# A change to a kernel

A Trainium2 kernel in raw Bass. Each change is traced through the code before it is run; then its result is given, and at the end why.

## The inputs

From the reference program:

~~~python
D_MODEL = 1024
BATCH = 1
SEQ = 256
DEPTH = 1
CHUNK = 64
D_MIX = 2 * D_MODEL
SSD_WIDTH = D_MIX // 2
SSD_HEAD_DIM = 64
SSD_HEADS = SSD_WIDTH // SSD_HEAD_DIM
SSD_GROUPS = 2
SSD_HPG = SSD_HEADS // SSD_GROUPS
SSD_STATE = 128
SSD_CONV = 4
SSD_CONV_CH = SSD_WIDTH + 2 * SSD_GROUPS * SSD_STATE
SC_WIDTH = D_MIX - SSD_WIDTH
SC_GROUP_DIM = 64
SC_GROUPS = SC_WIDTH // SC_GROUP_DIM
SC_CONV = 3
IN_COLS = SSD_WIDTH + SSD_CONV_CH + SSD_HEADS + 3 * SC_WIDTH
N_EXPERT_GROUPS = 4
EXPERTS_PER_GROUP = 8
N_EXPERTS = N_EXPERT_GROUPS * EXPERTS_PER_GROUP
TOP_K_IN_GROUP = 2
D_FF_EXPERT = D_MODEL // 2
EXPERT_BLOCK = 128
EPS = 1e-6
DEPTH_2 = 4
N_MIXERS = 3
N_FOX_LAYERS = (DEPTH_2 + 2) // 3
N_GLA_LAYERS = (DEPTH_2 + 1) // 3
N_GDN_LAYERS = DEPTH_2 // 3
RMS_EPS = 1e-6
FOX_HEADS = 8
FOX_HEAD_DIM = D_MODEL // FOX_HEADS
FOX_WIDTH = FOX_HEADS * FOX_HEAD_DIM
FOX_BLOCK = 128
FOX_FGATE_BIAS = 3.0
FOX_IN_DIM = 4 * FOX_WIDTH + FOX_HEADS
GLA_HEADS = 4
GLA_RANK = 16
def setup_inputs(seed=0):
    out = dict(first_inputs(seed))
    for name, value in second_inputs(seed + 1).items():
        if name != "x":
            out[name + "_2"] = value
    return out
def setup_inputs(seed=0):
    import zlib
    import numpy as np
    out = dict(_drawn_inputs(seed))
    spreads = {}
    factors = {'fox_q_gain_2': 8.0, 'fox_k_gain_2': 8.0, 'gla_o_gain_2': 4.555, 'gdn_o_gain_2': 5.685}
    for name, (base, spread) in spreads.items():
        noise = np.random.default_rng([zlib.crc32(name.encode()), seed]).standard_normal(out[name].shape)
        drawn = base * np.exp(spread * noise) if base else spread * noise
        out[name] = jnp.asarray(drawn.astype(out[name].dtype))
    for name, factor in factors.items():
        out[name] = (out[name] * factor).astype(out[name].dtype)
    return out
~~~

## The kernel

This version passes the check below. Parts that the changes do not touch are left out, as marked.

~~~python
from contextlib import ExitStack
import concourse.bass as bass
from concourse import mybir
F32 = mybir.dt.float32
F32R = mybir.dt.float32r
I32 = mybir.dt.int32
ALU = mybir.AluOpType
ACT = mybir.ActivationFunctionType
AX = mybir.AxisListType
P = 128
T = 256
NT = T // P
D = 1024
KD = D // P
BLK = 512
EPS = 1e-6
RSQRT_SEED = 1597463007.0
SLOTS = 4
SLOT = KD * BLK
UNITS = 4
UNIT = SLOT // UNITS
PARTS = 3
# ... lines 23 to 27 left out
NG, EPG = 4, 8
NE = NG * EPG
QUAD = 4
CAP = P // QUAD
NQ = NE // QUAD
# ... lines 33 to 38 stand in the diff
VEC_B = [("norm_w", 32), ("gdn_conv_w", 64)]
NA = sum(n for _, n in VEC_A)
NB = sum(n for _, n in VEC_B)
VCOL = {}
for _tab, _start in ((VEC_A, 0), (VEC_B, P)):
    for _name, _n in _tab:
        VCOL[_name] = _start
        _start += _n
# ... lines 47 to 53 left out
PROJ_BASE, _n = {}, 0
for _l in LAYERS:
    PROJ_BASE[_l] = _n
    _n += 2 * PROJ_BLOCKS[_l]
OUT_GROUPS = {_l: 2 if _l == "ssd" else 1 for _l in LAYERS}
UNIT_BASE, PAIR_BASE, _n, _m = {}, {}, 0, 0
for _l in LAYERS:
    UNIT_BASE[_l] = _n
    UNIT_BASE[_l + "_out"] = _n + UNITS * PROJ_BLOCKS[_l]
    _n += UNITS * (PROJ_BLOCKS[_l] + 2 * OUT_GROUPS[_l])
    PAIR_BASE[_l] = _m
    _m += 4 * OUT_GROUPS[_l]
RING_BASE, _n = {}, 0
for _l in LAYERS:
    RING_BASE[_l] = _n
    _n += PROJ_BLOCKS[_l]
    RING_BASE[_l + "_out"] = _n
# ... lines 71 to 77 stand in the diff
    ROWN[_name] = (len(ROWN), _n, _tiles)
    _n += _tiles
SOFT_USE = {"ssd": 1, "fox0": 2, "gdn": 3, "fox1": 4}
ROW_USE = {"ssd": 1, "fox0": 2, "gdn": 3, "fox1": 4}
SHARE = {"ssd": 4, "gla": 2}
SPREAD_BASE, SPREAD_END, _n = {}, [], 0
for _name in ROWN:
    SPREAD_BASE[_name] = _n
    _, _before, _tiles = ROWN[_name]
    for _i in range(_tiles // 2 // SHARE.get(_name, 1)):
        SPREAD_END.append(_before // 2 + (_i + 1) * SHARE.get(_name, 1))
        _n += 1
# ... lines 90 to 92 left out
X_BEFORE = {"moe": 4, "fox0": 6, "gla": 10, "gdn": 14, "fox1": 18, "end": 22}
NORMS = ["ssd", "moe", "fox0", "gla", "gdn", "fox1"]
SPLIT_NORMS = [_n for _n in NORMS if _n != "moe"]
SQS = ["ssd", "moe", "final", "fox0", "gla", "gdn", "fox1"]
HALVED = ("moe", "gla", "gdn", "fox1")
SQ_BEFORE, _n = {}, 0
for _name in SQS:
    SQ_BEFORE[_name] = _n
    _n += 4 if _name in HALVED else 2
def build(nc, x_in, norm_mix, w_in, ssd_conv_w, ssd_conv_b, dt_bias, a_log, d_skip, ssd_norm, sc_conv_w,
# ... lines 103 to 105 left out
    ctx = ExitStack()
    with ctx:
        def sb(name, shape, dt=F32):
            return ctx.enter_context(nc.sbuf_tensor(name, shape, dt))
        def sem(name):
            return ctx.enter_context(nc.semaphore(name))
        ring = sb("ring", [P, SLOTS, SLOT])
# ... lines 113 to 120 stand in the diff
        onehot = sb("onehot", [P, 32])
        colsel64 = sb("colsel64", [P, 8, 16])
        ident = sb("ident", [P, P])
        ones = sb("ones", [P, P])
        qgain = sb("qgain", [P, 1])
        upper = sb("upper", [P, P])
        supper = sb("supper", [P, P])
        slower = sb("slower", [P, P])
        upper64 = sb("upper64", [P, P])
        negmask = sb("negmask", [P, 2, P])
        iota_i = sb("iota_i", [P, CAP], I32)
        iota = sb("iota", [P, CAP])
        vec = sb("vec", [P, 2 * P])
        ss = sb("ss", [P, 12])
        w_dt = sb("w_dt", [P, KD, SSD_H])
        w_f = sb("w_f", [P, 2, KD, FOX_H])
        w_low = sb("w_low", [P, KD, 16])
        w_ab = sb("w_ab", [P, KD, 16])
        w_rt = sb("w_rt", [P, KD, NG + NE])
        w_gup = sb("w_gup", [16, BLK])
        g_ffn = sb("g_ffn", [P, KD // 2, 2])
        cols = sb("cols", [16, 8])
        ncols = sb("ncols", [16, 2])
        dsk = sb("dsk", [P, 8])
        heads = sb("heads", [P, 3, 2 * 16])
        rows = sb("rows", [16, 4, T])
        tok = sb("tok", [P, 8, 16])
        count_i = sb("count_i", [1, 1], I32)
        bank = [ctx.enter_context(nc.psum_tensor(f"bank{i}", [P, 512], F32)) for i in range(8)]
        cmf = cm[:].rearrange("p a b -> p (a b)")
        hnTf = hnT[:].rearrange("p a b -> p (a b)")
        def tiles(a, n, inner=T):
            return cmf[:, a * T:(a + n) * T].rearrange("p (n i) -> p n i", i=inner)
        def b2(i):
            return bank[i][:].rearrange("p (a b) -> p a b", b=T)
# ... lines 156 to 162 stand in the diff
            "ss_ready", "xn_ready", "turned", "hnT_act", "hnT_dve", "x_ready", "gained",
            "hnT_high", "hnT_own", "hnT_split", "high_ready", "low_ready", "unit_done", "proj_copied", "small_done",
            "sq_ready", "sq_summed", "rownorm_ready", "spread_done", "spread_used",
            "out_high", "out_low",
            "lin_ready", "tanh_ready", "z_tanh", "z_ready",
# ... lines 168 to 170 left out
            "rt_done", "rt_arg", "rt_exp", "rt_mask", "rt_rank", "rt_passes", "moe_sel", "moe_sg", "moe_gath", "moe_xg", "moe_tanh",
            "moe_h", "moe_gt", "moe_gtc", "moe_ht", "moe_htc", "moe_ya", "moe_yd", "moe_scat", "moe_acc", "moe_done",
            "fox_s", "fox_l", "fox_e", "fox_p", "fox_t", "fox_tc", "fox_o", "fox_oc",
            "gla_low", "gla_gate", "gla_arg", "gla_ln", "gla_dec", "gla_exp", "gla_qk", "gla_at", "gla_atc", "gla_kt",
            "gla_ktc", "gla_st", "gla_stc", "gla_o", "gla_oc",
            "gdn_row_free", "gdn_beta_exp", "gdn_last", "gdn_col_arg", "gdn_col_exp", "gdn_conv_done", "gdn_qk_ready",
            "gdn_xt", "gdn_xtc", "gdn_kt", "gdn_ktc", "gdn_bc", "gdn_arg", "gdn_exp", "gdn_x", "gdn_turned", "gdn_q_ready",
            "gdn_qt_ready", "gdn_power", "gdn_r", "gdn_r_ready", "gdn_uw", "gdn_u_ready", "gdn_w_ready", "gdn_s",
            "gdn_s_ready", "gdn_ws", "gdn_new", "gdn_o", "gdn_oc",
        )}
        ready = [sem(f"slot_ready{i}") for i in range(SLOTS)]
        ov_ready, ov_used = sem("ov_ready"), sem("ov_used")
        earlier = sb("earlier", [P, 8, 8])
        def column(r, R):
            return onehot[:, 15 - r:15 - r + R]
        def row_of(r, R, n=P):
            return ident[0:R, r:r + 1].to_broadcast([R, n])
        def tf(a, n):
            return cmf[:, a * T:(a + n) * T]
        used_floats = [0]
        def view(*shape):
            size = 1
            for k in shape:
# ... lines 194 to 196 left out
            if len(shape) == 2:
                return a.rearrange("p (a b) -> p a b", a=shape[0])
            return a
        m_xg, m_S, m_SG, m_gt = view(KD, P), view(NT, P), view(NT, P), view(T)
        m_tanh, m_silu, m_h, m_ht, m_y = view(FF), view(FF), view(FF), view(FF), view(2, BLK)
# ... lines 202 to 204 left out
        r_mask, r_gate, r_pm, r_pass = view(NT, NE), view(NT, NE + QUAD), view(NT, NE + QUAD), view(2, 16)
        r_prod = view(NT * NG * EPG).rearrange("p (t g e) -> p t g e", t=NT, g=NG)
        assert used_floats[0] <= 40 * T
# ... lines 208 to 216 left out
        sqf = sq[:].rearrange("p a b c -> p (a b c)")
        g_Q, g_QT, g_R, g_dt = ([a[:, i * 512:(i + 1) * 512] for a in (hnTf, sqf)] for i in range(4))
# ... lines 219 to 225 left out
        g_kbg, g_kdec = tf(32, 4), tf(36, 4)
        def slot_value(n):
            return 32 * (n // SLOTS + 1)
        def released(n):
            for l in LAYERS:
# ... lines 231 to 237 stand in the diff
                if 0 <= i < PROJ_BLOCKS[l] + 2 * OUT_GROUPS[l]:
                    n = RING_BASE[l] + i
                    w = ring[:, n % SLOTS, :].rearrange("p (c n) -> p c n", n=BLK)
                    if i < PROJ_BLOCKS[l] and KINDS[l][i] == "channels":
                        return n, w[:, :, m * P:(m + 1) * P], P
                    return n, w[:, 2 * m:2 * m + 2, :], BLK
        def part(x, u, width):
            return x[:, u % PARTS, :].rearrange("p (c n) -> p c n", n=width)
        def bank_units(layer, b):
            if KINDS[layer][b // 2] == "channels":
                return UNIT_BASE[layer] + 2 * b + 2
            return UNIT_BASE[layer] + UNITS * (b // 2 + 1)
        def block_halves(w, col):
            v = w[:, col:col + BLK].rearrange("(c p) n -> p c n", p=P)
            return [v[:, 0:4, :], v[:, 4:8, :]]
        up_v = [w.rearrange("(q j) (b p r) f -> q b p j (r f)", j=QUAD, p=P, r=2) for w in (w_gate, w_up)]
# ... lines 254 to 265 stand in the diff
                   [SSD_W + SSD_XBC + SSD_H + BLK * i for i in range(2)] +
                   [BLK * i for i in range(2)],
            "fox0": [BLK * i for i in range(8)], "fox1": [BLK * i for i in range(8)],
            "gla": [BLK * i for i in range(6)],
            "gdn": [BLK * i for i in range(6)],
# ... lines 271 to 273 left out
        block = ctx.enter_context(nc.Block())
        @block.sync
        def _(sp):
# ... lines 277 to 285 left out
            assert len(late) == N_LATE
            def load_small(loads, done):
                for dst, src in loads:
                    sp.dma_start(dst, src, allow_slow_non_contiguous=True).then_inc(done, 16)
            for t in range(NT):
                sp.dma_start(x_res[:, t, :], x_in[0, t * P:(t + 1) * P, :]).then_inc(s["x_loaded"], 16)
            def put(n, halves):
                i = n % SLOTS
                if n >= SLOTS:
                    sp.wait_ge(*released(n - SLOTS))
                for dst, src in halves:
                    sp.dma_start(dst, src).then_inc(ready[i], 16)
            def put_block(n, w, col):
                halves = block_halves(w, col)
                put(n, [(slot_half(n % SLOTS, h).rearrange("p (c n) -> p c n", c=4), halves[h]) for h in (0, 1)])
            for l in LAYERS:
                for i, col in enumerate(col_of[l]):
                    if l == "ssd" and i == SLOTS + 2:
                        load_small(late, s["late_loaded"])
                    put_block(RING_BASE[l] + i, w_of[l], col)
                groups = wo_of[l].shape[0] // D
                for i in range(2 * groups):
# ... lines 308 to 322 stand in the diff
                    with sp.If(passes > 1):
                        sp.wait_ge(s["ring_used"], NQ * MOE_STEPS)
# ... lines 325 to 331 stand in the diff
            for k in range(4):
                n, t = k // 2, k % 2
                sp.wait_ge(s["x_ready"], X_BEFORE["end"] - 3 + k)
                c = slice(n * BLK, (n + 1) * BLK)
                sp.dma_start(out[0, t * P:(t + 1) * P, c], x_res[:, t, c]).then_inc(s["out_stored"], 16)
            sp.wait_ge(s["out_stored"], 16 * 4)
        @block.gpsimd
        def _(pool):
# ... lines 340 to 345 left out
            link(nc.gpsimd.affine_select(out=ident[:], in_=ident[:], compare_op=ALU.not_equal, fill=1.0, base=0,
# ... lines 347 to 352 left out
            link(nc.gpsimd.iota(iota_i[:], pattern=[[1, CAP]], base=0, channel_multiplier=0))
            link(nc.gpsimd.tensor_copy(iota[:], iota_i[:]))
            def select(a, op, fill, base, pattern, cmul):
                link(nc.gpsimd.affine_select(out=a, in_=a, compare_op=op, fill=fill, base=base,
# ... lines 357 to 369 left out
        def _(act):
# ... lines 371 to 381 left out
            for tab, dst in zip((VEC_A, VEC_B), staged):
                at = 0
                for name, k in tab:
                    src = srcs[name]
                    flat = src.rearrange("a b c -> (a b c)") if len(src.shape) == 3 else src.rearrange("a b -> (a b)")
                    act.dma_start(dst[at:at + k, :], flat.rearrange("(r p) -> r p", p=P)).then_inc(s["vec_loaded"], 16)
# ... lines 388 to 391 left out
            def half_sum(name, n):
                for t in range(NT):
                    act.wait_ge(s["x_ready"], X_BEFORE[name] - 3 + 2 * n + t)
                    c = slice(n * BLK, (n + 1) * BLK)
# ... lines 396 to 398 left out
            def high(end):
                for u in range(n_high[0], end):
                    n, w, width = unit_of(u)
                    act.wait_ge(ready[n % SLOTS], slot_value(n))
                    if u >= PARTS:
                        act.wait_ge(s["unit_done"], u - PARTS + 1)
                    af(part(w_h, u, width), w, ACT.Copy).then_inc(s["high_ready"], 1)
                n_high[0] = max(n_high[0], end)
            def layer_start(name):
                if name == "ssd":
                    act.wait_ge(s["x_loaded"], 16 * NT)
                    square_sum(name)
                elif name == "fox0":
                    for t in range(NT):
                        act.wait_ge(s["gained"], t + 1)
                        af(sqf[:, t * D:(t + 1) * D], vtm[:, t, :], ACT.Square, accum_out=ss[:, 8 + t:9 + t]).then_inc(s["ss_ready"], 1)
                else:
                    half_sum(name, 0)
                    if name != "moe":
                        high(UNIT_BASE[name] + 2)
                    half_sum(name, 1)
                if name not in ("ssd", "moe"):
                    high(UNIT_BASE[name] + 3)
            def out_high(name, pair, src, n=1):
                k = 2 * (pair % 4)
                if pair >= 4:
                    act.wait_ge(s["unit_done"], UNIT_BASE[name + "_out"] + UNITS + pair % 4 + 1)
                af(hnT_h[:, k:k + 2 * n, :], src, ACT.Copy).then_inc(s["out_high"], n)
            def norm_copies(u, col, split=True):
                for b in (0, 2):
                    act.wait_ge(s["turned"], 4 * u + b + 1)
                    for j in (0, 1):
                        i = af(hnT[:, 2 * b + j, :], b2(4 if b and not split else 6)[:, j, :], ACT.Copy,
                               scale=vec[:, col + 2 * b + j:col + 2 * b + j + 1])
                    i.then_inc(s["hnT_act"], 1)
                    if split:
                        act.wait_ge(s["hnT_act"], 2 * u + b // 2 + 1)
                        af(hnT_h[:, 2 * b:2 * b + 2, :], hnT[:, 2 * b:2 * b + 2, :], ACT.Copy).then_inc(s["hnT_high"], 1)
            def copy_bank(layer, b, dst, scale=1.0):
                g = PROJ_BASE[layer] + b
                done = bank_units(layer, b)
                high(min(done + PARTS, UNIT_BASE[layer + "_out"] + PARTS))
                act.wait_ge(s["unit_done"], done)
# ... lines 442 to 444 left out
            def squares(name, k, src):
                _, before, _ = ROWN[name]
                g = before // 4 + k
                if g >= 2:
                    act.wait_ge(s["sq_summed"], g - 1)
                af(sq[:, g % 2].rearrange("p a b -> p (a b)"), src, ACT.Square).then_inc(s["sq_ready"], 1)
            def silu_z(li, z0, summed):
                act.wait_ge(s["sq_summed"], summed)
                for b in (0, 1):
                    af(sq[:, b].rearrange("p a b -> p (a b)"), cmf[:, (z0 + 4 * b) * T:(z0 + 4 * b + 4) * T],
                       ACT.Tanh).then_inc(s["z_tanh"], 1)
            def softplus_row(k, src, dst, parts):
                act.wait_ge(s["row_arg"], k)
                link(af(dst[0:parts], src[0:parts], ACT.Exp, scale=-1.0))
                af(dst[0:parts], dst[0:parts], ACT.Ln, bias=1.0).then_inc(s["row_ln"], 1)
# ... lines 460 to 469 left out
            assert len(early) == N_EARLY
            for dst, src in early:
                act.dma_start(dst, src, allow_slow_non_contiguous=True).then_inc(s["small_loaded"], 16)
            act.wait_ge(s["vec_ready"], 1)
            norm_copies(0, VCOL["norm_mix"])
            high(PARTS)
            act.wait_ge(s["small_loaded"], 16 * N_EARLY)
            af(ncols[0:16, 0:1], cols[0:16, 0:1], ACT.Exp)
            af(ncols[0:8, 1:2], cols[0:8, 4:5], ACT.Exp).then_inc(s["cols_ready"], 1)
            def ssd_tanh(b):
                if b in SSD_TANH_AFTER:
                    act.wait_ge(s["lin_ready"], SSD_TANH_AFTER.index(b) + 1)
                    af(vtm[:, 1, :], vtm[:, 0, :], ACT.Tanh).then_inc(s["tanh_ready"], 1)
# ... lines 483 to 501 left out
            for i in range(8):
                c, hq = i // 4, i % 4
                act.wait_ge(s["ssd_seg"], i + 1)
                m = hnTf[:, (i % 2) * 512:(i % 2) * 512 + 512]
                if c == 1:
                    ce = hnTf[:, 1024 + (i % 2) * 512:1536 + (i % 2) * 512]
# ... lines 508 to 523 left out
            act.dma_start(cmf[:, 40 * T:44 * T], final_norm.rearrange("(a d) -> a d", a=1).to_broadcast([P, D]))\
               .then_inc(s["fnorm_loaded"], 16)
# ... lines 526 to 531 left out
            def act_quad(it, used, base):
                act.wait_ge(used, base + STEPS_UP - 1)
# ... lines 534 to 538 left out
                act.wait_ge(used, base + MOE_STEPS)
# ... lines 540 to 588 left out
            def gla():
# ... lines 590 to 597 left out
                for b in range(4):
                    copy_bank("gla", 4 + b, vtm[:, b % 2, (b // 2) * BLK:(b // 2 + 1) * BLK])
                    if b:
                        act.wait_ge(s["gla_dec"], 1)
                        dst, src, scale = ((20, 16, 1.0), (24, 16, -1.0), (28, 28, 1.0))[b - 1]
                        af(tf(dst, 4), tf(src, 4), ACT.Exp, scale=scale / 16).then_inc(s["gla_exp"], 1)
# ... lines 604 to 619 left out
            def gdn():
# ... lines 621 to 625 left out
                for b in range(12):
                    copy_bank("gdn", b, tf(2 * b, 2), 0.5 if b >= 8 else 1.0)
                    if b in GDN_TANH_AFTER:
                        k = GDN_TANH_AFTER.index(b)
                        act.wait_ge(s["lin_ready"], 3 + k + 1)
                        af(vtm[:, 1, :], vtm[:, 0, :], ACT.Tanh).then_inc(s["tanh_ready"], 1)
# ... lines 632 to 670 left out
        def _(dve):
# ... lines 672 to 735 left out
            def norm(name, col):
                u = NORMS.index(name)
                token_scale(name)
                for t in range(NT):
                    src = vtm if name == "fox0" else x_res
                    v.tensor_scalar(hn[:, t, :], src[:, t, :], ss[:, 4 + t:5 + t], None,
                                    ALU.mult).then_inc(s["xn_ready"], 1)
                for b in (1, 3):
# ... lines 744 to 750 left out
                    v.tensor_copy(hnT_h[:, 2 * b:2 * b + 2, :], hnT[:, 2 * b:2 * b + 2, :]).then_inc(s["hnT_own"], 1)
# ... lines 752 to 756 left out
            def row_roots(name, R, scale):
                r, before, n = ROWN[name]
                dve.wait_ge(s["sq_summed"], (before + n) // 4)
# ... lines 760 to 779 left out
            def add_projection(li):
                done = UNIT_BASE[LAYERS[li] + "_out"] + 2 * UNITS * (OUT_GROUPS[LAYERS[li]] - 1)
                following = ["moe", "gla", "gdn", "fox1", None][li]
                for k in range(4):
# ... lines 784 to 788 left out
                    dve.wait_ge(s["unit_done"], done + UNITS * (n + 1))
# ... lines 790 to 815 left out
            def conv_silu(k, t0, weights, stride, bias, done, units, turned):
                lin = [vtm[:, 0, i * T:(i + 1) * T] for i in range(4)]
                conv([cm[:, t0 + i, :] for i in range(4)], lin, weights, stride, 4, bias, units).then_inc(s["lin_ready"], 1)
# ... lines 819 to 930 left out
            def ssd_out(i, spread):
# ... lines 932 to 936 left out
            dve.wait_ge(s["rt_done"], 1)
# ... lines 938 to 995 left out
            def dve_quad(q, it, g, used, base):
# ... lines 997 to 1008 left out
                dve.wait_ge(used, base + STEPS_UP)
# ... lines 1010 to 1012 left out
            def dve_quad_end(it, used, base):
                dve.wait_ge(used, base + MOE_STEPS)
# ... lines 1015 to 1042 left out
            dve.wait_ge(s["fnorm_loaded"], 16)
            for t in range(NT):
                v.tensor_tensor(vtm[:, t, :], x_res[:, t, :], tf(40, 4), ALU.mult).then_inc(s["gained"], 1)
            token_scale("final")
            dve.wait_ge(s["gained"], NT)
            for t in range(NT):
                v.tensor_scalar(x_res[:, t, :], vtm[:, t, :], ss[:, 4 + t:5 + t], None, ALU.mult).then_inc(s["x_ready"], 1)
            dve.wait_ge(s["x_ready"], X_BEFORE["fox0"])
            def fox(occ, li, name):
# ... lines 1052 to 1075 left out
                def logits(h):
                    dve.wait_ge(s["fox_s"], occ * FOX_H + h + 1)
                    src = bank[f_banks[h % 3]]
# ... lines 1079 to 1296 left out
        def _(pe):
# ... lines 1298 to 1329 left out
            def project(name, first, end):
                for i in range(first, end):
                    kind = KINDS[name][i]
                    for m in range(UNITS):
                        u, g = UNIT_BASE[name] + UNITS * i + m, PROJ_BASE[name] + 2 * i
# ... lines 1335 to 1339 left out
                        if kind == "channels":
                            wh, wl = part(w_h, u, P), part(w_l, u, P)
                            for k in range(KD):
                                x = products(b2((g + m // 2) % 4)[:, m % 2, :], (wh[:, k, :], wl[:, k, :]),
                                             (hnT_h[:, k, :], hnT_l[:, k, :]), k == 0, k == KD - 1)
                        else:
                            wh, wl = part(w_h, u, BLK), part(w_l, u, BLK)
                            for t in range(NT):
                                for j in (0, 1):
                                    k, tt = 2 * m + j, slice(t * P, (t + 1) * P)
                                    x = products(bank[(g + t) % 4][:], (hnT_h[:, k, tt], hnT_l[:, k, tt]),
                                                 (wh[:, j, :], wl[:, j, :]), k == 0, k == KD - 1)
                        x.then_inc(s["unit_done"], 1)
            def sum_squares(name, R, pick, batches=None):
                _, before, n = ROWN[name]
                for i in range(n):
# ... lines 1356 to 1360 left out
                    for t in range(NT):
                        x = mm(bank[SUM_BANK][:, t * R:(t + 1) * R], sq[:, g % 2, i % 4, t * P:(t + 1) * P], pick(i),
                               start=(i == 0 and t == 0), stop=(i == n - 1 and t == NT - 1), skip_group_check=True)
                    if i % 4 == 3:
                        x.then_inc(s["sq_summed"], 1)
# ... lines 1366 to 1381 left out
            def out_projection(name, groups=None):
                for g in (range(OUT_GROUPS[name]) if groups is None else groups):
                    for n in (0, 1):
                        if name == "ssd" and g == 0 and n == 1:
                            pe.wait_ge(s["ssd_yready"], 1)
                        for m in range(UNITS):
                            u = UNIT_BASE[name + "_out"] + UNITS * (2 * g + n) + m
# ... lines 1389 to 1391 left out
                            wh, wl = part(w_h, u, BLK), part(w_l, u, BLK)
                            for t in range(NT):
                                for j in (0, 1):
                                    k, tt = 2 * m + j, slice(t * P, (t + 1) * P)
                                    x = products(bank[t + 2 * n][:], (hnT_h[:, k, tt], hnT_l[:, k, tt]),
                                                 (wh[:, j, :], wl[:, j, :]), g == 0 and k == 0,
                                                 g == OUT_GROUPS[name] - 1 and k == KD - 1)
                            x.then_inc(s["unit_done"], 1)
            pe.wait_ge(s["ident_ready"], 1)
            pe.wait_ge(s["vec_loaded"], 16 * (len(VEC_A) + len(VEC_B)))
            tr(bank[5][:, 0:NA], cm[0:NA, 0, 0:P], ident[0:NA, 0:NA]).then_inc(s["vec_turned"], 1)
            tr(bank[5][:, P:P + NB], cm[0:NB, 1, 0:P], ident[0:NB, 0:NB]).then_inc(s["vec_turned"], 1)
# ... lines 1404 to 1408 left out
            pe.wait_ge(s["small_loaded"], 16 * N_EARLY)
# ... lines 1410 to 1420 left out
            for k in range(4):
# ... lines 1422 to 1424 left out
                for j in range(4):
                    x = tr(b4(k % 2)[:, j, :], cm[:, 8 + 4 * hf + j, c * P:(c + 1) * P], ident[:])
# ... lines 1427 to 1430 left out
            for g in range(2):
                tr(b4(3)[:, g, :], cm[:, 16 + g, 0:P], ident[:])
            mm(bank[3][:, 2 * P:2 * P + 16], row_of(P - 1, P), tok[:, 0, :], start=True, stop=True)
            for j in range(4):
                c, g = j // 2, j % 2
                x = mm(b4(2)[:, j, :], cm[:, 16 + g, c * P:(c + 1) * P], cm[:, 18 + g, c * P:(c + 1) * P], start=True, stop=True)
# ... lines 1437 to 1440 left out
            for g in range(2):
                x = mm(bank[6 + g][:], tiles(30, 1, P)[:, g, :], hn[:, 0, g * BLK:(g + 1) * BLK], start=True, stop=True)
# ... lines 1443 to 1452 left out
            for i in range(8):
# ... lines 1454 to 1459 left out
                for j in range(4):
                    h = 4 * hq + j
                    dst = b2(2 + hq)[64 * (h % 2):64 * (h % 2) + 64, j // 2, c * P:(c + 1) * P]
                    m = hnTf[:, (i % 2) * 512 + j * P:(i % 2) * 512 + (j + 1) * P]
                    x = mm(dst, vtm[:, c, 64 * h:64 * h + 64], m, start=True, stop=(c == 0))
                    if c == 1:
                        ce = hnTf[:, 1024 + (i % 2) * 512 + j * P:1024 + (i % 2) * 512 + (j + 1) * P]
# ... lines 1467 to 1473 left out
            u = NORMS.index("moe")
            for t in range(NT):
                pe.wait_ge(s["x_ready"], X_BEFORE["moe"] - 1 + t)
                for k in range(KD):
# ... lines 1478 to 1481 left out
            normed("moe")
            pe.wait_ge(s["late_loaded"], 16 * N_LATE)
            for t in range(NT):
                for k in range(KD):
                    x = mm(bank[5][:, t * (NG + NE):(t + 1) * (NG + NE)], hnT[:, k, t * P:(t + 1) * P], w_rt[:, k, :],
                           start=(k == 0), stop=(k == KD - 1))
            x.then_inc(s["rt_done"], 1)
# ... lines 1489 to 1495 left out
            def gather(g, acc):
                pe.wait_ge(s["moe_sel"], g + 1)
                pe.wait_ge(s["moe_acc"], acc)
                for k in range(KD):
                    for t in range(NT):
                        own = slice(2 * P * (k // 2) + k % 2, 2 * P * (k // 2 + 1), 2)
                        x = mm(b4(5 + k // 4)[:, k % 4, :], hn[:, t, own], m_S[:, t, :],
                               start=(t == 0), stop=(t == NT - 1))
                x.then_inc(s["moe_gath"], 1)
            def pe_quad(q, it, g, wait_slot, release):
# ... lines 1506 to 1515 stand in the diff
                pe.wait_ge(s["moe_sg"], it + 1)
                pe.wait_ge(s["moe_gtc"], it + 1)
                for t in range(NT):
                    x = tr(bank[7][:, t * P:(t + 1) * P], m_SG[:, t, :], ident[:])
                x.then_inc(s["moe_gt"], 1)
                pe.wait_ge(s["moe_h"], it + 2)
                pe.wait_ge(s["moe_htc"], it + 1)
                for c in range(STEPS_DOWN):
                    x = tr(b4(2)[:, c, :], m_h[:, c * P:(c + 1) * P], ident[:])
                x.then_inc(s["moe_ht"], 1)
# ... lines 1526 to 1536 stand in the diff
                pe.wait_ge(s["moe_ya"], it + 1)
                pe.wait_ge(s["moe_yd"], it + 1)
                pe.wait_ge(s["moe_xg"], g + 2)
                for k in range(4):
# ... lines 1541 to 1553 stand in the diff
                with pe.Fori(1, passes) as p:
# ... lines 1555 to 1561 stand in the diff
                pe.wait_ge(s["row_ready"], use)
                for k, (src, R) in enumerate(pairs):
                    x = tr(bank[5][:, T + R * k:T + R * k + R], src, ident[0:R, 0:R])
                x.then_inc(s["row_turned"], 1)
            def fox(occ, li, name):
# ... lines 1567 to 1580 left out
                def scores(h):
# ... lines 1582 to 1584 left out
                    q, kk = cm[:, h, :], cm[:, 8 + h, :]
# ... lines 1586 to 1591 left out
                for h in range(FOX_H):
# ... lines 1593 to 1605 left out
                    mm(o[:, 0:P], vtm[:, 0, h * P:(h + 1) * P], pt[:, 0:P], start=True, stop=True)
                    mm(o[:, P:T], vtm[:, 0, h * P:(h + 1) * P], pt[:, P:2 * P], start=True, stop=False)
                    mm(o[:, P:T], vtm[:, 1, h * P:(h + 1) * P], pt[:, 2 * P:3 * P], start=False, stop=True)\
                        .then_inc(s["fox_o"], 1)
                out_projection(name)
            def gla():
# ... lines 1612 to 1623 left out
                for h in range(GLA_H):
                    for t in range(NT):
                        i, tt = 2 * h + t, slice(t * P, (t + 1) * P)
                        x = mm(b4(i // 4)[:, i % 4, :], cm[:, 4 + h, tt], cm[:, h, tt], start=True, stop=True)
                x.then_inc(s["gla_at"], 1)
                for t in range(NT):
                    for h in range(GLA_H):
                        x = tr(b4(2 + t)[:, h, :], cm[:, 28 + h, t * P:(t + 1) * P], ident[:])
                x.then_inc(s["gla_kt"], 1)
                kdec = [tf(40 + 2 * t, 2) for t in range(NT)]
                def update(c):
                    t, lo = c // 2, 64 * (c % 2)
                    for h in range(GLA_H):
                        x = mm(b2(2 * (c % 2) + h // 2)[:, h % 2, :], kdec[t][lo:lo + 64, h * P:(h + 1) * P],
                               vtm[lo:lo + 64, t, h * GLA_DV:(h + 1) * GLA_DV], start=True, stop=True)
                    x.then_inc(s["gla_st"], 1)
                pe.wait_ge(s["gla_atc"], 1)
                for h in range(GLA_H):
                    for j in (0, 1):
                        for t in range(NT):
                            i = 2 * h + t
                            mm(b2(4 + h)[:, j, t * P:(t + 1) * P], vtm[:, t, h * GLA_DV + j * P:h * GLA_DV + (j + 1) * P],
# ... lines 1646 to 1649 left out
                for c in range(1, 4):
                    pe.wait_ge(s["gla_stc"], c)
                    for h in range(GLA_H):
                        for j in (0, 1):
                            x = mm(b2(4 + h)[:, j, c * 64:(c + 1) * 64], gla_states[(c - 1) % 2][:, h, j * P:(j + 1) * P],
                                   cm[:, h, c * 64:(c + 1) * 64], start=False, stop=(c == 3 and j == 1), skip_group_check=True)
# ... lines 1656 to 1661 left out
            def gdn():
# ... lines 1663 to 1680 left out
                for k in range(4):
# ... lines 1682 to 1684 left out
                    for j in range(4):
                        x = tr(b4(k % 2)[:, j, :], cm[:, 8 + 4 * hf + j, c * P:(c + 1) * P], ident[:])
                    x.then_inc(s["gdn_xt"], 1)
                pe.wait_ge(s["gdn_qk_ready"], 1)
                for c in range(NT):
                    for h in range(GDN_QH):
                        x = tr(b4(2 + c)[:, h, :], cm[:, 4 + h, c * P:(c + 1) * P], ident[:])
# ... lines 1692 to 1695 left out
                def decays(c, hf):
# ... lines 1697 to 1699 left out
                    for j in range(2):
                        k = cm[:, 4 + 2 * hf + j, cc]
                        mm(b4(b[1])[:, j, :], k, k, start=True, stop=True)
                        x = mm(b4(b[1])[:, 2 + j, :], k, cm[:, 2 * hf + j, cc], start=True, stop=True)
                    x.then_inc(s["gdn_bc"], 1)
                decays(0, 0)
                for c in range(NT):
# ... lines 1707 to 1736 left out
                    for hf in (0, 1):
                        pe.wait_ge(s["gdn_r_ready"], 14 * c + 13 + hf)
                        R = blocks(g_R[hf])
                        for h in range(4):
                            if c == 1:
                                mm(b4(g_banks[hf][4])[:, h, :], blocks(g_kbg)[:, 4 * hf + h, :], R[:, h, :], start=True, stop=True)
                            x = mm(b4(g_banks[hf][3])[:, h, :], R[:, h, :], vtm[:, c, (4 * hf + h) * P:(4 * hf + h + 1) * P],
# ... lines 1744 to 1793 left out
~~~

## The check

Each version is built for the chip and then run in the instruction-level simulator with its race detector on. The run must end, and the outputs must be finite and agree with the reference within bounds. A version can fail by a data race, a semaphore race, a deadlock, NaN or inf, wrong values, a read of memory that it has not written, or a refusal by the build. The simulator fills memory that was never written with NaN and refuses most reads of bytes that still belong to an earlier tile.

## Change 1, to the kernel above

~~~diff
--- before.py
+++ after.py
@@ -33,6 +33,7 @@
 FF = 512
 STEPS_UP, STEPS_DOWN = KD, FF // P
 MOE_STEPS = STEPS_UP + STEPS_DOWN
+EXTRA = 5
 VEC_A = [("ssd_conv_w", 48), ("ssd_conv_b", 12), ("ssd_norm", 8), ("sc_conv_w", 24), ("sc_norm", 8),
          ("norm_mix", 8), ("norm_ffn", 8), ("fox_q_gain", 2), ("fox_k_gain", 2), ("gla_o_gain", 2),
          ("gla_b_gate", 4), ("gdn_o_gain", 1)]
@@ -71,7 +72,7 @@
     _n += 2 * OUT_GROUPS[_l]
     if _l == "ssd":
         RING_BASE["moe"] = _n
-        _n += NQ * MOE_STEPS
+        _n += NQ * MOE_STEPS - EXTRA
 ROWN = {}
 _n = 0
 for _name, _tiles in (("sc", 8), ("ssd", 8), ("fox0", 16), ("gla", 8), ("gdn_qk", 8), ("gdn_o", 8), ("fox1", 16)):
@@ -113,8 +114,12 @@
         x_res = sb("x_res", [P, NT, D])
         hn = sb("hn", [P, NT, D])
         hnT = sb("hnT", [P, KD, T])
-        hnT_h, hnT_l = sb("hnT_h", [P, KD, T], F32R), sb("hnT_l", [P, KD, T], F32R)
-        w_h, w_l = sb("w_h", [P, PARTS, UNIT], F32R), sb("w_l", [P, PARTS, UNIT], F32R)
+        with ExitStack() as parts:
+            def split(name, shape):
+                return parts.enter_context(nc.sbuf_tensor(name, shape, F32R))
+            hnT_h, hnT_l = split("hnT_h", [P, KD, T]), split("hnT_l", [P, KD, T])
+            w_h, w_l = split("w_h", [P, PARTS, UNIT]), split("w_l", [P, PARTS, UNIT])
+        spare = sb("spare", [P, 2 * KD * T + 2 * PARTS * UNIT])
         cm = sb("cm", [P, 44, T])
         vtm = sb("vtm", [P, NT, D])
         sq = sb("sq", [P, 2, 4, T])
@@ -156,7 +161,7 @@
         def b4(i):
             return bank[i][:].rearrange("p (a b) -> p a b", b=P)
         s = {n: sem(n) for n in (
-            "x_loaded", "vec_loaded", "small_loaded", "late_loaded", "fnorm_loaded", "out_stored", "ring_used",
+            "x_loaded", "vec_loaded", "small_loaded", "late_loaded", "fnorm_loaded", "out_stored", "ring_used", "extra_ready",
             "pool_chain", "ident_ready", "consts_ready",
             "dve_chain", "act_chain", "moe_chain", "pass_chain", "sp_turn",
             "vec_turned", "vec_ready", "cols_ready",
@@ -231,7 +236,8 @@
                 b = RING_BASE[l]
                 if b <= n < b + PROJ_BLOCKS[l] + 2 * OUT_GROUPS[l]:
                     return s["low_ready"], UNIT_BASE[l] + UNITS * (n - b + 1)
-            return s["ring_used"], n - RING_BASE["moe"] + 1
+            e = n - RING_BASE["moe"]
+            return s["ring_used"], e + 1 + (EXTRA if e >= SLOTS else 0)
         def unit_of(u):
             for l in LAYERS:
                 i, m = (u - UNIT_BASE[l]) // UNITS, (u - UNIT_BASE[l]) % UNITS
@@ -254,12 +260,22 @@
         down_v = w_down.rearrange("(q j) (c p) n -> q c p j n", j=QUAD, p=P)
         def slot_half(i, h):
             return ring[:, i, h * (SLOT // 2):(h + 1) * (SLOT // 2)]
-        def moe_halves(i, q, j):
+        cm_free = cm[:, 24:40, :].rearrange("p a b -> p (a b)")
+        H = SLOT // 2
+        extra = [[vtm[:].rearrange("p a b -> p (a b)"), sq[:].rearrange("p a b c -> p (a b c)")],
+                 [cm_free[:, 0:H], cm_free[:, H:2 * H]], [spare[:, 0:H], spare[:, H:2 * H]],
+                 [spare[:, 2 * H:3 * H], spare[:, 3 * H:4 * H]], [spare[:, 4 * H:5 * H], hnTf]]
+        assert len(extra) == EXTRA
+        def ring_halves(i):
+            return [slot_half(i, h) for h in (0, 1)]
+        def moe_loads(halves, q, j):
             if j < STEPS_UP:
-                return [(slot_half(i, h).rearrange("p (e x) -> p e x", e=QUAD // 2),
+                return [(halves[h].rearrange("p (e x) -> p e x", e=QUAD // 2),
                          up_v[j % 2][q, j // 2][:, 2 * h:2 * h + 2, :]) for h in (0, 1)]
-            return [(slot_half(i, h).rearrange("p (e f) -> p e f", e=QUAD // 2),
+            return [(halves[h].rearrange("p (e f) -> p e f", e=QUAD // 2),
                      down_v[q, j - STEPS_UP][:, 2 * h:2 * h + 2, :]) for h in (0, 1)]
+        def expert_of(halves, e):
+            return halves[e // 2][:, (e % 2) * (SLOT // QUAD):(e % 2 + 1) * (SLOT // QUAD)]
         col_of = {
             "ssd": [SSD_W + BLK * i for i in range(3)] +
                    [SSD_W + SSD_XBC + SSD_H + D + BLK * i for i in range(4)] +
@@ -308,15 +324,28 @@
                     g = groups - 1 - i // 2
                     put_block(RING_BASE[l + "_out"] + i, wo_of[l][g * D:(g + 1) * D, :], BLK * (i % 2))
                 if l == "ssd":
-                    base = RING_BASE["moe"]
-                    for j in range(MOE_STEPS):
-                        put(base + j, moe_halves((base + j) % SLOTS, 0, j))
-                    with sp.Fori(1, NQ) as q:
+                    n = RING_BASE["moe"]
+                    for q in (0, 1):
                         for j in range(MOE_STEPS):
-                            i = (base + j) % SLOTS
+                            k = j - SLOTS
+                            if q == 0 and 0 <= k < EXTRA:
+                                if k == 0:
+                                    sp.wait_ge(s["sq_summed"], 4)
+                                if k == 2:
+                                    sp.wait_ge(s["unit_done"], UNIT_BASE["ssd_out"] + 4 * UNITS)
+                                if k == EXTRA - 1:
+                                    sp.wait_ge(s["rt_done"], 1)
+                                for dst, src in moe_loads(extra[k], q, j):
+                                    sp.dma_start(dst, src).then_inc(s["extra_ready"], 16)
+                            else:
+                                put(n, moe_loads(ring_halves(n % SLOTS), q, j))
+                                n += 1
+                    with sp.Fori(2, NQ) as q:
+                        for j in range(MOE_STEPS):
+                            i = (n + j) % SLOTS
                             sp.wait_ge(s["ring_used"], q * MOE_STEPS + (j - SLOTS + 1))
                             sp.sem_inc(s["sp_turn"], 1)
-                            for dst, src in moe_halves(i, q, j):
+                            for dst, src in moe_loads(ring_halves(i), q, j):
                                 sp.dma_start(dst, src).then_inc(ready[i], 16)
                     sp.wait_ge(s["rt_passes"], 1)
                     passes = sp.value_load(count_i[0:1, 0:1], min_val=1, max_val=T // CAP)
@@ -325,7 +354,7 @@
                         with sp.Fori(1, passes) as p:
                             with sp.Fori(0, NQ) as q:
                                 for j in range(MOE_STEPS):
-                                    for dst, src in moe_halves(0, q, j):
+                                    for dst, src in moe_loads(ring_halves(0), q, j):
                                         sp.dma_start(dst, src).then_inc(ov_ready, 16)
                                     sp.wait_ge(ov_used, (p - 1) * (NQ * MOE_STEPS) + q * MOE_STEPS + (j + 1))
                                     sp.sem_inc(s["sp_turn"], 1)
@@ -1506,10 +1535,10 @@
                 pe.wait_ge(s["moe_xg"], g + 1)
                 pe.wait_ge(s["moe_h"], it + 1)
                 for j in range(STEPS_UP):
-                    w, a, b = wait_slot(q, j).rearrange("p (e r f) -> p e r f", e=QUAD, r=2), j % 2, j // 2
+                    w, a, b = wait_slot(q, j), j % 2, j // 2
                     for r in (0, 1):
                         for e in range(QUAD):
-                            x = mm(bank[a][CAP * e:CAP * (e + 1), :], m_xg[:, 2 * b + r, CAP * e:CAP * (e + 1)], w[:, e, r, :],
+                            x = mm(bank[a][CAP * e:CAP * (e + 1), :], m_xg[:, 2 * b + r, CAP * e:CAP * (e + 1)], expert_of(w, e)[:, r * FF:(r + 1) * FF],
                                    start=(b == 0 and r == 0), stop=(b == KD // 2 - 1 and r == 1), tile_position=(0, CAP * e))
                     x.then_inc(release, 1)
                 gather(g + 1, it + 1)
@@ -1526,11 +1555,11 @@
                 pe.wait_ge(s["moe_htc"], it + 2)
                 pe.wait_ge(s["moe_acc"], it + 1)
                 for c in range(STEPS_DOWN):
-                    w = wait_slot(q, STEPS_UP + c).rearrange("p (e n) -> p e n", e=QUAD)
+                    w = wait_slot(q, STEPS_UP + c)
                     for n in (0, 1):
                         for e in range(QUAD):
                             x = mm(bank[3 + n][CAP * e:CAP * (e + 1), :], m_ht[:, c * P + CAP * e:c * P + CAP * (e + 1)],
-                                   w[:, e, n * BLK:(n + 1) * BLK], start=(c == 0), stop=(c == STEPS_DOWN - 1),
+                                   expert_of(w, e)[:, n * BLK:(n + 1) * BLK], start=(c == 0), stop=(c == STEPS_DOWN - 1),
                                    tile_position=(0, CAP * e))
                     x.then_inc(release, 1)
                 pe.wait_ge(s["moe_gtc"], it + 2)
@@ -1541,13 +1570,20 @@
                     t, n = k // 2, k % 2
                     x = mm(bank[[5, 6, 3, 4][k]][:], m_gt[:, t * P:(t + 1) * P], m_y[:, n, :], start=True, stop=True)
                 x.then_inc(s["moe_scat"], 1)
-            base = RING_BASE["moe"]
+            def first_slot(q, j):
+                if SLOTS <= j < SLOTS + EXTRA:
+                    pe.wait_ge(s["extra_ready"], 32 * (j - SLOTS + 1))
+                    return extra[j - SLOTS]
+                n = RING_BASE["moe"] + (j if j < SLOTS else j - EXTRA)
+                pe.wait_ge(ready[n % SLOTS], slot_value(n))
+                return ring_halves(n % SLOTS)
             def ring_slot(q, j):
-                i = (base + j) % SLOTS
-                pe.wait_ge(ready[i], q * (32 * MOE_STEPS // SLOTS) + slot_value(base + j))
-                return ring[:, i, :]
+                n = RING_BASE["moe"] + MOE_STEPS - EXTRA + j
+                pe.wait_ge(ready[n % SLOTS], (q - 1) * (32 * MOE_STEPS // SLOTS) + slot_value(n))
+                return ring_halves(n % SLOTS)
             gather(0, 1)
-            with pe.Fori(0, NQ) as q:
+            pe_quad(0, 0, 0, first_slot, s["ring_used"])
+            with pe.Fori(1, NQ) as q:
                 pe_quad(q, q, q, ring_slot, s["ring_used"])
             passes = pe.value_load(count_i[0:1, 0:1], min_val=1, max_val=T // CAP)
             with pe.If(passes > 1):
@@ -1555,7 +1591,7 @@
                     gather(p * (NQ + 1), p * NQ + 1)
                     def ov_slot(q, j):
                         pe.wait_ge(ov_ready, (p - 1) * (32 * NQ * MOE_STEPS) + q * (32 * MOE_STEPS) + 32 * (j + 1))
-                        return ring[:, 0, :]
+                        return ring_halves(0)
                     with pe.Fori(0, NQ) as q:
                         pe_quad(q, p * NQ + q, p * (NQ + 1) + q, ov_slot, ov_used)
             def turn_rows(use, name, pairs):
~~~

### Trace

1. The hunks in order.
- `EXTRA = 5`: a new constant.
- `RING_BASE["moe"]` is followed by `NQ * MOE_STEPS - EXTRA` blocks, which moves every later ring index by 5.
- `hnT_h`, `hnT_l`, `w_h`, `w_l` are allocated in an inner ExitStack that closes. `spare`, F32, is then allocated on the freed bytes.
- The semaphore `extra_ready` is new.
- `released` gets a jump of EXTRA for e >= SLOTS.
- `extra`, `ring_halves`, `moe_loads`, `expert_of` replace `moe_halves`. They touch vtm, sq, cm[24:40], spare and hnT.
- SP: quads 0 and 1 are unrolled, with five loads of quad 0 going to `extra`; the loop starts at 2. The overflow loop uses `ring_halves(0)`.
- PE: `expert_of` operands in banks 0, 1, 3, 4; `first_slot`, `ring_slot`, a peeled quad 0, and a loop from 1.

2. Sizes. SLOT = 8*512 = 4096 floats and H = 2048. `spare` has 2*8*256 + 2*3*1024 = 10240 = 5H floats, and the highest slice ends at 5H. The four released tensors total 2048+2048+3072+3072 = 10240, so the footprint does not grow. vtm, sq and hnT each hold 2048 floats. cm[24:40] holds 16*256 = 4096 = 2H. All bounds close.

3. Expert layout. Formerly expert e was at e*1024 in the 4096-float slot. `expert_of` gives halves[e//2] at (e%2)*1024, which is the same place. For the up weights, `r * FF` picks row r; for the down weights, `n * BLK` picks columns. Each `(p e x)` half has e = 2 and x = 1024. `spare` is F32 like `ring`, so the operands keep the same dtype pairing.

4. Ring arithmetic. PROJ_BLOCKS for ssd is 3+4+2+2 = 11, plus 4 out blocks, so RING_BASE["moe"] = 15. Quad 0 puts n = 15..18 for j = 0..3 and n = 19..21 for j = 9..11. Quad 1 puts 22..33. The SP loop begins at n = 34.
PE: `first_slot` with j = 9 gives 15+4 = 19, which agrees. `ring_slot` at q = 1, j = 0 gives n = 15+12-5 = 22, slot 2, value 32*(5+1) = 192. At q = 2 the value is 192+96 = 288 = slot_value(34), slot 2. At q = 7, j = 11, n is 33+72 = 105, the last moe block. fox0 starts at 106.

5. Are the releases right? n = 19 waits released(15): ring_used 1. n = 22 waits released(18): e = 3, value 4. n = 23 waits released(19): e = 4, value 4+1+5 = 10, and block 19 was step 9, whose release makes 10. In the loop at q = 2, j = 0 the wait is 24-3 = 21; slot 2 held n = 30, which is step 20, count 21. For fox0, n = 106 waits released(102): e = 87, value 93, step 92. These counts close, and PE still makes 12 increments per quad, so the waits `base + STEPS_UP` of the other engines keep their meaning.

6. Who still uses the borrowed bytes? For spare, `unit_done >= UNIT_BASE["ssd_out"] + 4 * UNITS` means all 16 out units are done, so PE has finished reading hnT_h, hnT_l, w_h and w_l. `layer_start("moe")` calls no `high`, and SPLIT_NORMS omits moe. For hnT, `rt_done` comes from the last router matmul, and later gathers read hn. Later `high` writes for fox0 wait for a ready slot loaded after `ring_used` 93, which follows quad 0. That closes the way back.

7. Is sq free at `sq_summed >= 4`? sc contributes 2 and ssd 2, so the squares have been read. The scratch output of `half_sum` (lines 396 to 398) is left out, and fox0's variant writes sqf; its place for moe cannot be settled. The ssd output sources in `ssd_out` are left out too, as is the full use of cm[24:40]. The shown moe views sum to 4864 floats, plus 304 of the shown r_ views, which is 5168 against 24*256 = 6144; lines 202 to 204 are unseen. None of this proves a fault.

8. Can SP deadlock at its new waits? It reaches `sq_summed` only after moe blocks 15..18 are issued, which themselves need low_ready of out blocks 11..14, so all ssd weights are already loaded. `unit_done` and `rt_done` do not need the extra loads. PE's first four steps use ring slots already requested. No cycle appears.

9. Does `extra_ready` identify a load? SP issues, for k = 0, two DMAs of +16 each; k = 1 has no wait between, so two more follow at once. k = 2 and 3 share one passed `unit_done` wait and are also issued back to back. No wait on `extra_ready`, and no consumption by PE, separates k = 0 from k = 1. PE does `pe.wait_ge(s["extra_ready"], 32 * (j - SLOTS + 1))`: 32 at j = 4, 64 at j = 5, 96, 128, 160.
The Trainium skill's DMA page ("Why a DMA increments its semaphore by 16 and not by 1") says each of up to 16 engines posts its own +1, that two DMAs in flight sharing one semaphore can meet a wait early, and that each in-flight slot needs its own semaphore. It also says completion is not FIFO per issuing engine.
With four DMAs in flight, 32 may be made of, say, 12 from vtm's half, 10 from sq's and 10 from the cm halves. PE would then read vtm or sq while a load still writes it.

10. Does another wait hide this? At j = 4 PE waits only for `extra_ready`; earlier waits for ready[3], 0, 1, 2 concern different DMAs. Only the last threshold, 160, names the full total. The ring avoids this with `ready[i]`: both halves of one load share it, the wait takes their full 32, and the next load to that slot waits for a release. `ov_ready` is likewise gated by `ov_used` each step. So the thresholds 32 to 128 are the one place where partial sums of overlapping DMAs are awaited.

11. Weighing. Index arithmetic, sizes and waits on the borrowed buffers hold as far as printed. The fault is the shared `extra_ready`: waits 32 and 64 can be met by different increments, which is visible to a detector without depending on timing. The same hole makes a data race on vtm and sq possible, and an unseen reader of those or cm[24:40] could add another. A semaphore race is the forecast; a pass is left only if the detector treats one queue's DMAs as ordered.

Verdict before the run: it fails with a semaphore race (chance of passing: 24 in 100).

### Result

The version failed with a semaphore race.

~~~text
SemaphoreRace: PE (I-5851) waits for semaphore $107 extra_ready >= 32, which can be met by SP (I-119) (incremented it to 16), SP (I-120) (incremented it to 32) and also by SP (I-129) (incremented it to 144), SP (I-130) (incremented it to 160): on hardware the wait may pass after either.
~~~

## Trying a fix

Step 9 found it, with the waits of step 10: PE's 32 at j = 4 counts the k = 0 increments to 16 and 32, while k = 4's increments to 144 and 160 stay unordered against them. Waiting for the full 32 * EXTRA = 160 cures every threshold without another semaphore.

~~~diff
--- before.py
+++ after.py
@@ -1573,5 +1573,5 @@
             def first_slot(q, j):
                 if SLOTS <= j < SLOTS + EXTRA:
-                    pe.wait_ge(s["extra_ready"], 32 * (j - SLOTS + 1))
+                    pe.wait_ge(s["extra_ready"], 32 * EXTRA)
                     return extra[j - SLOTS]
                 n = RING_BASE["moe"] + (j if j < SLOTS else j - EXTRA)
~~~

The ten increments of 16 make exactly 160, so no increment is left out of the count. No deadlock arises: the ten transfers wait only for `sq_summed`, `unit_done` and `rt_done`, all reached before PE's step 4. PE now waits for all five blocks at once, but keeps the borrowed buffers. The risk is a data race that the first fault hid, on sq, vtm or cm[24:40], whose left-out users may still be active at `sq_summed` 4. Chance of passing: 66 in 100.

The patched version passed the check.

The run confirms that waiting for 160 closes the race and that no second fault surfaced; the patched version was not run on a chip. The patch adds more order than needed: steps 4 to 7 lose their overlap with later loads. A semaphore for each borrowed buffer, as `ready[i]` is for each ring slot, would keep it. The forecast's "wait only for" is false: the transfers also follow the puts of blocks 15 to 18, which wait on `low_ready`.

## Why change 1 failed

The rule is from the Trainium skill's DMA page: a partial value of a semaphore that several DMAs in flight share names none of them. Before the change every load of a weight block into the ring went through `put` or the SP loops, where a release separated two loads on one semaphore. On a chip PE could multiply by weights that have not fully landed; the page records stale reads in this pattern on trn2. This kernel was not run there.

The trace in hindsight. Step 9 decided it, with step 10 contrasting the `ready[i]` and `ov_ready` protocols. Rechecked and holding: 11 projection blocks, base 15, last moe block 105, thresholds 192 and 288, and view sums 4864 and 5168. The example in step 9 takes four DMAs in flight. Since PE itself passes the `rt_done` matmul before j = 4, all ten can be. Step 7 left `half_sum`, `ssd_out` and the use of `cm[24:40]` open on left-out lines. The patched version keeps those buffers and SP's load points, so those doubts are settled for the check.

To carry over. When prefetch loads are issued ahead into several buffers, check whether anything makes each load wait for the previous one's completion or use. If nothing does, a threshold on one shared DMA semaphore that is below the total of the loads in flight identifies no load. Either each buffer gets its own semaphore awaited at its full count, or each load is made to wait for the previous one, or the first use waits for the total of all the loads. The last two give up overlap.
